# A change to a kernel

A Trainium2 kernel in raw Bass. Each change is traced through the code before it is run; then its result is given, and at the end why.

## The inputs

From the reference program:

~~~python
D_MODEL = 2048
BATCH = 1
SEQ = 512
DEPTH = 2
N_MIXERS = 2
BLOCK = 128
NEG_INF = -1e30
RMS_EPS = 1e-6
FOX_HEAD_DIM = 64
FOX_HEADS = D_MODEL // FOX_HEAD_DIM
FOX_WIDTH = FOX_HEADS * FOX_HEAD_DIM
FOX_IN = 4 * FOX_WIDTH + FOX_HEADS
SWA_HEAD_DIM = 64
SWA_Q_HEADS = D_MODEL // SWA_HEAD_DIM
SWA_KV_HEADS = SWA_Q_HEADS // 8
SWA_GROUP = SWA_Q_HEADS // SWA_KV_HEADS
SWA_WINDOW = 128
SWA_WIDTH = SWA_Q_HEADS * SWA_HEAD_DIM
SWA_KV_WIDTH = SWA_KV_HEADS * SWA_HEAD_DIM
SWA_IN = 2 * SWA_WIDTH + 2 * SWA_KV_WIDTH
ROPE_THETA = 500000.0
ROT_DIM = SWA_HEAD_DIM // 4
N_FOX_LAYERS = (DEPTH + 1) // 2
N_SWA_LAYERS = DEPTH // 2
DEPTH_2 = 1
CHUNK = 64
D_RWKV = D_MODEL // 2
D_HGRN = D_MODEL - D_RWKV
RWKV_HEAD = 64
RWKV_HEADS = D_RWKV // RWKV_HEAD
DECAY_RANK = max(32, int(round(1.8 * D_RWKV ** 0.5 / 32)) * 32)
A_RANK = max(32, int(round(1.8 * D_RWKV ** 0.5 / 32)) * 32)
VRES_RANK = max(32, int(round(1.3 * D_RWKV ** 0.5 / 32)) * 32)
HGRN_EXPAND = 128
def setup_inputs(seed=0):
    out = dict(first_inputs(seed))
    for name, value in second_inputs(seed + 1).items():
        if name != "x":
            out[name + "_2"] = value
    return out
def setup_inputs(seed=0):
    import zlib
    import numpy as np
    out = dict(_drawn_inputs(seed))
    spreads = {}
    factors = {'norm_g': 6.604,
     'swa_sinks': 34.329,
     'final_g': 2.683,
     'w_decay_up_2': 8.0,
     'a0_2': 7.577,
     'a_up_2': 2.82,
     'k_k_2': 45.332,
     'k_a_2': 6.186,
     'ln_x_w_2': 20.57,
     'ln_x_b_2': 47.664,
     'g_norm_w_2': 15.595,
     'ln_b_2': 2.809}
    for name, (base, spread) in spreads.items():
        noise = np.random.default_rng([zlib.crc32(name.encode()), seed]).standard_normal(out[name].shape)
        drawn = base * np.exp(spread * noise) if base else spread * noise
        out[name] = __import__('jax').numpy.asarray(drawn.astype(out[name].dtype))
    for name, factor in factors.items():
        out[name] = (out[name] * factor).astype(out[name].dtype)
    return out
~~~

## The kernel

This version passes the check below. Parts that the changes do not touch are left out, as marked.

~~~python
from contextlib import ExitStack
import numpy as np
import concourse.bass as bass
from concourse import mybir
F32 = mybir.dt.float32
F32R = mybir.dt.float32r
BF16 = mybir.dt.bfloat16
U8 = mybir.dt.uint8
ALU = mybir.AluOpType
ACT = mybir.ActivationFunctionType
AX_X = mybir.AxisListType.X
P = 128
D = 2048
SEQ = 512
TT = SEQ // P
KT = D // P
N = 512
HD = 64
GROUPS = D // N
GH = N // HD
HEADS = D // HD
PAIRS = HEADS // 2
# ... lines 23 to 31 left out
ROT = 8
# ... lines 33 to 42 left out
FOX0, OUT0 = 0, PAIRS
# ... lines 44 to 56 left out
WORDS = 54848
# ... lines 58 to 61 left out
def build(nc, a, out):
    with ExitStack() as ctx:
        def sb(name, shape, dt=F32):
            return ctx.enter_context(nc.sbuf_tensor(name, shape, dt))
        def sem(name):
            return ctx.enter_context(nc.semaphore(name))
# ... lines 68 to 73 left out
        mc, mc_split = twin("mc", WORDS - 32768)
        banks = [ctx.enter_context(nc.psum_tensor(f"bank{b}", [P, N], F32)) for b in range(8)]
# ... lines 76 to 84 left out
        class Carve:
            def __init__(self, region, at_=0):
                self.region, self.at = region, at_
            def __call__(self, *shape, dt=F32):
                n = int(np.prod(shape))
                words = n if dt == F32 else (n * 2 + 3) // 4
                v = self.region[:, self.at:self.at + words]
                self.at += words
                assert self.at <= self.region.shape[1], self.at
                if dt != F32:
                    v = v.bitcast(dt)
                names = "abcd"[:len(shape)]
                if len(shape) > 1:
                    v = v.rearrange(f"p ({' '.join(names)}) -> p {' '.join(names)}",
                                    **{x: s for x, s in zip(names, shape)})
                return v
# ... lines 101 to 110 left out
        eps = {e: small[:, 12 + k:13 + k] for k, e in enumerate((RMS_EPS, LN_EPS, GN_EPS, HGRN_EPS))}
        def programs():
            h_hi, h_lo = [ma_split[:, x:x + 8192].rearrange("p (k s) -> p k s", k=KT) for x in (0, 8192)]
            y_hi, y_lo = [mb_split[:, x:x + 8192].rearrange("p (k s) -> p k s", k=KT) for x in (0, 8192)]
            x_chan = mb[:, 0:8192].rearrange("p (k s) -> p k s", k=KT)
# ... lines 116 to 125 stand in the diff
            pt_at = fx.at
# ... lines 127 to 135 stand in the diff
            scratch.at = pt_at
            f0, f1, f2, f3 = [scratch(SEQ) for _ in range(4)]
            sx = Carve(area, SEQ)
            kvtok, kzs, qtok = sx(TT, N), sx(SEQ), sx(TT, N)
            sx.at += SEQ
            o_raw = qtok.rearrange("p t n -> p (t n)").rearrange("p (c s) -> p c s", c=4)
            sprob, sprobt, sgs = sx(2, 2, 2 * P), sx(2, 2, 2 * P), sx(2, SEQ)
            assert sx.at <= 8704
            rope_at = sx.at - 4 * SEQ
            kdup = sgs[:, 0, :].rearrange("p (t n) -> p t n", t=TT)
            diag = sgs[:, 1, :].rearrange("p (t n) -> p t n", t=TT)
            sx.at = 8704
# ... lines 148 to 155 left out
            junk = prob[:, 0, :]
# ... lines 157 to 159 left out
            bank_free = [sem(f"bank_free{j}") for j in range(4)]
# ... lines 161 to 163 left out
            gains_in = sem("gains_in")
            par_in, rope_in, zeroed, wfg_ready, f_done = (sem("params_in"), sem("rope_in"), sem("zeroed"), sem("w_f_scaled"),
                                                          sem("f_done"))
# ... lines 167 to 172 stand in the diff
            res_in = [sem("res_in0"), sem("res_in1")]
            x1_turned, x1_sq, x1_stored = sem("x1_turned"), sem("x1_squared"), sem("x1_stored")
            ss_ready, rstd_ready, diag_ready = sem("row_squares"), sem("rstd_ready"), sem("diag_ready")
# ... lines 176 to 181 left out
            S_BANK, T_BANK, O_BANK = (banks[4], banks[5]), banks[6], banks[7]
# ... lines 183 to 192 left out
            def products(pe, b, lhs_w, act_hi, act_lo, needs, slot0=None, tiles=range(4)):
                for kt in range(KT):
# ... lines 195 to 200 left out
                    for j in tiles:
                        c = slice(j * P, (j + 1) * P)
                        if kt == 0 and b:
                            pe.wait_ge(bank_free[j], freed(b, j))
                        if lhs_w:
                            mm = pe.matmul(banks[j][:], wh[:, c], act_hi[:, kt, :], start=(kt == 0), stop=False)
                            pe.matmul(banks[j][:], wl[:, c], act_hi[:, kt, :], start=False, stop=False)
                            last = pe.matmul(banks[j][:], wh[:, c], act_lo[:, kt, :], start=False, stop=(kt == KT - 1))
                        else:
                            mm = pe.matmul(banks[j][:], act_hi[:, kt, c], wh, start=(kt == 0), stop=False)
                            pe.matmul(banks[j][:], act_hi[:, kt, c], wl, start=False, stop=False)
                            last = pe.matmul(banks[j][:], act_lo[:, kt, c], wh, start=False, stop=(kt == KT - 1))
# ... lines 213 to 216 left out
                        yield 4 * kt + j
            def fox_scores(pe, c, k):
                n, e, b = 8 * c + k, k // TT, k % TT
# ... lines 220 to 231 stand in the diff
                pe.wait_ge(p_norm, n + 1)
                if n:
                    pe.wait_ge(t_out, n)
                for kb in range(k % TT + 1):
# ... lines 236 to 242 stand in the diff
                    pe.wait_ge(f_abs, 1)
                for t in range(TT):
                    mm = pe.transpose(O_BANK[:, t * P:(t + 1) * P], v_raw[:, t * P:(t + 1) * P], ident[:])
                mm.then_inc(v_turned, 1)
            def fox_values(pe, c):
                pe.wait_ge(t_out, 8 * c + 8)
                pe.wait_ge(v_out, c + 1)
                for kb in range(TT):
                    for e in range(2):
                        hs = slice(e * HD, (e + 1) * HD)
                        mm = pe.matmul(O_BANK[hs, kb * P:SEQ], vt[:, kb, hs], probts[e][:, kb, kb * P:SEQ],
# ... lines 254 to 261 stand in the diff
                                fox_v(pe, c)
                            if k == 9:
                                fox_values(pe, c)
                            if k < 8:
                                fox_scores(pe, c, k)
                            if 1 <= k <= 8:
                                fox_turn(pe, c, k - 1)
            def x_block(b):
                return (0, b - OUT0 - 1) if OUT0 < b <= KV else (1, b - OUT1 - 1) if OUT1 < b <= RW0 else None
            def x_turn_side(pe, b, s):
                layer, n = x_block(b)
                first = KT * layer
                if s < 2:
                    for cc in (2 * s, 2 * s + 1):
                        for t in range(TT):
                            pe.wait_ge(bank_free[t], b)
# ... lines 278 to 287 left out
            def x_turn_act(act, b, s):
# ... lines 289 to 298 left out
                elif s == 2:
                    for t in range(TT):
                        if layer + n + t:
                            act.wait_ge(x1_sq, first + 4 * n + t)
                        act.activation(junk, xb[n % 2][:, t, :], ACT.Square, accum_out=ssq[:, t, n:n + 1]).then_inc(x1_sq, 1)
                if n == 3 and s == 3:
                    act.wait_ge(ss_ready, layer + 1)
                    act.activation(root4, ss4, ACT.Sqrt, bias=eps[RMS_EPS], scale=1.0 / D).then_inc(rb_root, 1)
                if n == 3 and s == 5:
                    act.wait_ge(ss_done, layer + 2)
                    act.activation(rb, banks[4][:], ACT.Copy).then_inc(rb_ready, 1)
# ... lines 310 to 354 left out
            def swa_scores(pe, g, k):
# ... lines 356 to 362 left out
                for b in (k % TT, k % TT + 1):
# ... lines 364 to 366 left out
                    for e in range(2):
                        hs = slice(e * HD, (e + 1) * HD)
                        pe.matmul(to(b, e), qt[hs, p, b * P:(b + 1) * P], kzs[hs, k0:k1], start=False, stop=True
                                  ).then_inc(s_done, 1)
            def swa_turn(pe, g, k):
# ... lines 372 to 381 left out
                mm.then_inc(t_done, 1)
            def swa_values(pe, g, k):
                n, p, b = UNITS0 + 16 * g + k, k // TT, k % TT
                pe.wait_ge(t_out, n + 1)
                if b == 0:
                    pe.wait_ge(o_out, PAIRS + 4 * g + p)
# ... lines 388 to 401 left out
            def first_pe(pe):
                for b in range(RW0):
                    if b == 1:
                        pe.wait_ge(consts_in, CONSTS)
                    def needs(kt):
# ... lines 407 to 412 left out
                        if b in (OUT0, OUT1):
                            pe.wait_ge(y_hi_ready, KT * (b == OUT1) + kt + 1)
                            pe.wait_ge(y_lo_ready, KT * (b == OUT1) + kt + 1)
                    outp = OUT0 <= b < KV or b >= OUT1
                    by_channel = b < OUT0 or SWA0 <= b < OUT1 and (b - SWA0) % 2 == 1
                    g = (b - SWA0) // 2
                    for point in products(pe, b, by_channel, y_hi if outp else h_hi, y_lo if outp else h_lo, needs):
                        s = point // 8
                        if SWA0 <= b <= OUT1:
# ... lines 422 to 431 stand in the diff
                            swa_turn_pe(pe, g, s)
                    if b == 0:
                        pe.wait_ge(zeroed, 2)
# ... lines 435 to 437 left out
                        for kt in range(KT):
                            mm = pe.matmul(O_BANK[0:HEADS, :], w_f[:, kt, :], x_chan[:, kt, :], start=(kt == 0),
                                           stop=(kt == KT - 1))
                        mm.then_inc(f_done, 1)
            def split_act(act, s):
                if s < TOTAL_SLOTS:
# ... lines 444 to 446 left out
                    act.activation(w_high[:, s % NH, :, :], w_raw[:, s % NR, :, :], ACT.Copy).then_inc(w_hi, 1)
            def fox_step_act(act, c, k):
                n = 8 * c + k
                if k < 8:
                    nk = (k % TT + 1) * P
                    act.wait_ge(max_ready, n + 1)
                    if n >= 2:
                        act.wait_ge(t_done, n - 1)
                    act.activation(prob[:, n % 2, 0:nk], S_BANK[n % 2][:, 0:nk], ACT.Exp, bias=nmax[:, k:k + 1],
                                   accum_out=rsum[:, k:k + 1]).then_inc(p_exp, 1)
                if k == 3:
                    act.wait_ge(v_turned, c + 1)
                    act.activation(vt.rearrange("p t n -> p (t n)"), O_BANK[:], ACT.Copy).then_inc(v_out, 1)
                if 1 <= k <= 8 and k % 2:
                    fox_turn_out(act, c, k - 1)
# ... lines 462 to 467 stand in the diff
                to = probts[k // TT][:, 0:b + 1, b * P:(b + 1) * P]
                frm = T_BANK[:, 0:(b + 1) * P].rearrange("p (k q) -> p k q", q=P)
                (eng.tensor_copy(to, frm) if eng is nc.vector else eng.activation(to, frm, ACT.Copy)).then_inc(t_out, 1)
            def swa_step_act(act, g, k):
                n, p, b = UNITS0 + 16 * g + k, k // TT, k % TT
                if k < 16:
                    nk = count(b)
                    i = 2 * (n % 4)
                    act.wait_ge(max_ready, n + 2 - n % 2)
                    act.wait_ge(t_done, n - 1)
# ... lines 478 to 485 left out
                if k >= 5 and k % 4 == 1:
                    p = (k - 5) // 4
                    act.wait_ge(pv_done, HEADS + 16 * g + 4 * p + 4)
                    act.activation(o_raw[:, p, :], O_BANK[:], ACT.Copy).then_inc(o_out, 1)
            def swa_turn_out(eng, g, k):
                n, b = UNITS0 + 16 * g + k, k % TT
                nk = count(b)
                eng.wait_ge(t_done, n + 1)
                if n - UNITS0 >= 2:
                    eng.wait_ge(pv_done, HEADS + n - UNITS0 - 1)
                to, frm = sprobt[:, n % 2, :, 0:nk], two(T_BANK[:], nk)
                (eng.tensor_copy(to, frm) if eng is nc.vector else eng.activation(to, frm, ACT.Copy)).then_inc(t_out, 1)
            def swa_y_act(act, g, p):
                act.wait_ge(wy, 4 * g + p + 1)
                act.activation(y_hi[:, 4 * g + p, :], sgate[:, p, :], ACT.Copy).then_inc(y_hi_ready, 1)
# ... lines 501 to 504 left out
            def swa_turned_act(act, g):
                if g == 0:
                    act.wait_ge(x1_stored, 16 * GROUPS)
                for ct in (0, 2):
                    act.wait_ge(q_turned, 4 * g + ct + 1)
                    act.activation(qt[:, ct, :], S_BANK[0][:], ACT.Copy).then_inc(q_out[0], 1)
                act.wait_ge(k_turned, g + 1)
                act.activation(kzs[0:HD, :], T_BANK[0:HD, :], ACT.Copy).then_inc(k_out[0], 1)
            def first_act(act):
                act.wait_ge(zeroed, 1)
# ... lines 515 to 517 left out
                for b in range(RW0):
                    g = (b - SWA0) // 2
                    for s in range(BLOCK_SLOTS):
                        if b == 0:
                            for kt in ((0, 1, 2, 3) if s == 0 else (2 * s + 2, 2 * s + 3) if s < 7 else ()):
# ... lines 523 to 525 left out
                                    act.wait_ge(x_in[kt // 2], 16)
                                act.activation(h_hi[:, kt, :], x_chan[:, kt, :], ACT.Copy,
                                               scale=gains_t[:, 0, kt:kt + 1]).then_inc(h_hi_ready, 1)
                                if kt >= 3:
# ... lines 530 to 535 stand in the diff
                                if 0 <= c < PAIRS:
# ... lines 537 to 549 stand in the diff
                            if (b - SWA0) % 2 == 1 and b < OUT1:
                                if s == 1:
                                    swa_turned_act(act, g)
                                for k in swa_steps(g, s):
                                    swa_step_act(act, g, k)
                            elif g >= 1:
                                if s == 0:
                                    for p in range(4):
                                        act.wait_ge(bank_free[p], b)
# ... lines 559 to 565 left out
                    if b == 0:
                        act.wait_ge(consts_in, CONSTS)
                        act.wait_ge(ss_done, 1)
                        act.activation(rb, T_BANK[:], ACT.Sqrt, bias=eps[RMS_EPS], scale=1.0 / D).then_inc(rb_root, 1)
                    if b == KV:
                        act.wait_ge(rstd_ready, 1)
                        for t in range(TT):
                            act.wait_ge(gemm_done, 4 * b + t + 1)
                            act.activation(kvtok[:, t, :], banks[t][:], ACT.Copy, scale=rstd4[:, t:t + 1]
                                           ).then_inc(bank_free[t], 1)
                    if SWA0 <= b < OUT1 and (b - SWA0) % 2 == 0:
# ... lines 577 to 579 left out
                        for t in (0, 2):
                            act.wait_ge(gemm_done, 4 * b + t + 1)
                            act.activation(qtok[:, t, :], banks[t][:], ACT.Copy, scale=rstd8[:, t:t + 1]
                                           ).then_inc(bank_free[t], 1)
            def split_dve(dve, s):
                if s < TOTAL_SLOTS:
                    dve.wait_ge(w_hi, s + 1)
                    dve.tensor_tensor(w_low[:, s % NR, :, :], w_raw[:, s % NR, :, :], w_high[:, s % NH, :, :].bitcast(F32),
                                      ALU.subtract).then_inc(w_lo, 1)
            def fox_step_dve(dve, st, c, k):
                n = 8 * c + k
                if k < 8:
                    nk = (k % TT + 1) * P
                    dve.wait_ge(s_done, n + 1)
# ... lines 594 to 602 left out
                if k == 9:
                    dve.wait_ge(pv_done, 2 * c + 2)
                    dve.wait_ge(gate_ready, c + 1)
                    dve.tensor_tensor(gate2[:, c % 2, :], O_BANK[:], gate2[:, c % 2, :], ALU.mult).then_inc(o_out, 1)
                    dve.wait_ge(y_hi_ready, c + 1)
                    dve.tensor_tensor(y_lo[:, c, :], gate2[:, c % 2, :], y_hi[:, c, :].bitcast(F32), ALU.subtract
                                      ).then_inc(y_lo_ready, 1)
            def fox_take(dve, st, c):
                if c == 0:
                    dve.wait_ge(rb_root, 1)
                    dve.reciprocal(rb, rb).then_inc(rb_ready, 1)
# ... lines 614 to 632 stand in the diff
            def forget_dve(dve, st):
                h = slice(0, HEADS)
                dve.wait_ge(f_done, 1)
                dve.tensor_tensor(f0[h, :], O_BANK[h, :], rb[h, :], ALU.mult).then_inc(f_abs, 1)
                dve.wait_ge(f_abs, 1)
                st(dve.tensor_scalar(f0[h, :], f0[h, :], b_f[h, :], None, ALU.add))
                st(dve.tensor_scalar(f1[h, :], f0[h, :], -1.0, None, ALU.mult))
                dve.tensor_tensor(f1[h, :], f1[h, :], f0[h, :], ALU.max).then_inc(f_abs, 1)
                st(dve.tensor_scalar(f2[h, :], f0[h, :], 0.0, None, ALU.min))
# ... lines 642 to 648 stand in the diff
                sn = sin_.unsqueeze(2).broadcast_to([P, TT, heads, ROT])
                v = [r[:, 0:TT * heads * ROT].rearrange("p (t h r) -> p t h r", t=TT, h=heads) for r in ropes]
                st(dve.tensor_tensor(v[0], x1, cs, ALU.mult))
# ... lines 652 to 654 left out
                st(dve.tensor_tensor(x1, v[0], v[1], ALU.subtract))
                return dve.tensor_tensor(x2, v[2], v[3], ALU.add)
            def swa_max(dve, st, g, k):
                n, p, b = UNITS0 + 16 * g + k, k // TT, k % TT
                i = slice(2 * (n % 4), 2 * (n % 4) + 2)
                h = slice(GH * g + 2 * p, GH * g + 2 * p + 2)
                for e in range(2):
                    dve.wait_ge(s_done, UNITS0 + 2 * (n - n % 2 - UNITS0) + 4)
# ... lines 663 to 667 left out
                dve.tensor_tensor(esink[:, i], nmax2[:, i], sinkb[:, h], ALU.add).then_inc(sink_in, 1)
            def swa_step_dve(dve, st, g, k):
                n, p, b = UNITS0 + 16 * g + k, k // TT, k % TT
                i = slice(2 * (n % 4), 2 * (n % 4) + 2)
                if k < 16:
                    nk = count(b)
# ... lines 674 to 678 left out
                if k < 16:
# ... lines 680 to 683 left out
                    dve.tensor_tensor(sprob[:, n % 2, :, 0:nk], sprob[:, n % 2, :, 0:nk],
                                      rden[:, i].unsqueeze(2).broadcast_to([P, 2, nk]), ALU.mult).then_inc(p_norm, 1)
            def swa_turned_dve(dve, g):
# ... lines 687 to 692 left out
                dve.tensor_copy(kzs[HD:P, :], T_BANK[HD:P, :]).then_inc(k_out[1], 1)
            def swa_y_dve(dve, g, p):
                dve.wait_ge(o_out, PAIRS + 4 * g + p + 1)
                dve.wait_ge(wgate, 4 * g + p + 1)
                dve.tensor_tensor(sgate[:, p, :], sgate[:, p, :], o_raw[:, p, :], ALU.mult).then_inc(wy, 1)
                dve.wait_ge(y_hi_ready, KT + 4 * g + p + 1)
                dve.tensor_tensor(y_lo[:, 4 * g + p, :], sgate[:, p, :], y_hi[:, 4 * g + p, :].bitcast(F32), ALU.subtract
# ... lines 700 to 709 stand in the diff
                    g = (b - SWA0) // 2
                    for s in range(BLOCK_SLOTS):
                        if b == 0:
                            for kt in ((0, 1, 2, 3) if s == 0 else (2 * s + 2, 2 * s + 3) if s < 7 else ()):
# ... lines 714 to 716 left out
                                dve.scalar_tensor_tensor(h_lo[:, kt, :], x_chan[:, kt, :], gains_t[:, 0, kt:kt + 1],
                                                         h_hi[:, kt, :].bitcast(F32), ALU.mult, ALU.subtract
                                                         ).then_inc(h_lo_ready, 1)
                                if kt:
                                    dve.wait_ge(sq_ready, kt + 1)
# ... lines 722 to 727 stand in the diff
                            dve.tensor_tensor(w_f, w_f, gains_t[:, 0, :].unsqueeze(2).broadcast_to([P, KT, HEADS]), ALU.mult
                                              ).then_inc(wfg_ready, 1)
                            st(dve.tensor_scalar(nsinkb, sinkb, -1.0, None, ALU.mult))
                        if b == 1 and s == 0:
                            dve.wait_ge(consts_in, CONSTS)
                        if b <= OUT0 + 1:
                            for c in (b - 2, b - 1):
                                if 0 <= c < PAIRS:
# ... lines 736 to 743 left out
                        if SWA0 <= b <= OUT1:
                            if b == SWA0 and s == 0:
                                dve.wait_ge(rope_in, 32)
                                for t in range(TT):
                                    dve.wait_ge(bank_free[t], KV + 1)
# ... lines 749 to 766 left out
                        if s == BLOCK_SLOTS - 1:
                            if b < OUT0:
                                fox_take(dve, st, b)
                            elif OUT0 <= b < KV or b >= OUT1:
                                n = b - (OUT0 if b < KV else OUT1)
                                dve.wait_ge(res_in[n % 2], 16 * (n // 2 + 1 + 2 * (b >= OUT1)))
                                for t in range(TT):
                                    dve.wait_ge(gemm_done, 4 * b + t + 1)
                                    to = xb[n % 2][:, t, :]
                                    dve.tensor_tensor(to, banks[t][:], to, ALU.add).then_inc(bank_free[t], 1)
                            elif b >= SWA0 and (b - SWA0) % 2 == 0:
                                for t in (1, 3):
                                    dve.wait_ge(gemm_done, 4 * b + t + 1)
                                    dve.tensor_scalar(qtok[:, t, :], banks[t][:], rstd8[:, t:t + 1], None, ALU.mult
                                                      ).then_inc(bank_free[t], 1)
                                for t in (0, 2):
                                    dve.wait_ge(bank_free[t], b + 1)
                                for t in (1, 3):
                                    dve.wait_ge(bank_free[t], b + 1)
# ... lines 786 to 791 left out
                            elif b >= SWA0:
                                dve.wait_ge(rb_ready, 2)
                                for p in range(4):
                                    dve.wait_ge(gemm_done, 4 * b + p + 1)
                                    dve.tensor_tensor(sgate[:, p, :], banks[p][:], rb, ALU.mult).then_inc(bank_free[p], 1)
            def first_sp(sp):
# ... lines 798 to 801 left out
                for to, frm in ((ident[:], "ident"), (identb[:], "identb"), (maskb[:], "maskb"), (small[:, 12:16], "eps"),
                                (tril4[:], "tril4"), (lmaskt[:], "lmaskt")):
                    sp.dma_start(to, a[frm]).then_inc(consts_in, 16)
# ... lines 805 to 809 left out
            def first_pool(pool):
                pool.dma_start(gains_t[:], a["gains_t"]).then_inc(gains_in, 16)
                pool.wait_ge(x_in[2], 16)
                pool.dma_start(w_f, a["w_f"]).then_inc(par_in, 16)
                pool.dma_start(b_f[0:HEADS, :], a["b_f"]).then_inc(par_in, 16)
                pool.dma_start(sinkb, a["sinks"].broadcast_to([P, HEADS])).then_inc(par_in, 16)
# ... lines 816 to 828 stand in the diff
                    for t in range(TT):
                        pool.wait_ge(bank_free[t], OUT0 + n + 1)
                    pool.dma_start(x1_rows[:, :, n * N:(n + 1) * N], xb[n % 2]).then_inc(x1_stored, 16)
                    if n < 2:
# ... lines 833 to 835 left out
                        pool.dma_start(xb[n], x_rows[:, :, (n + 2) * N:(n + 3) * N]).then_inc(res_in[n], 16)
                pool.wait_ge(x1_stored, 16 * GROUPS)
                pool.wait_ge(y_lo_ready, 2 * KT)
                for n in range(2):
                    pool.dma_start(xb[n], x1_rows[:, :, n * N:(n + 1) * N]).then_inc(res_in[n], 16)
                second_params(pool)
                for n in range(GROUPS):
                    for t in range(TT):
                        pool.wait_ge(bank_free[t], OUT1 + n + 1)
                    pool.dma_start(x2_rows[:, :, n * N:(n + 1) * N], xb[n % 2]).then_inc(x1_stored, 16)
                    if n < 2:
# ... lines 847 to 849 left out
                        pool.dma_start(xb[n], x1_rows[:, :, (n + 2) * N:(n + 3) * N]).then_inc(res_in[n], 16)
# ... lines 851 to 873 left out
            raw = mb[:, t_at:t_at + 4 * (SEQ + 1)].rearrange("p (j s) -> p j s", j=4)
# ... lines 875 to 920 left out
            PART_B, CHUNKS = 8, 12
# ... lines 922 to 951 left out
            D_BANK = banks[7]
# ... lines 953 to 977 left out
            C_BANK = {name: banks[b] for name, b, _ in CHUNK if b}
# ... lines 979 to 1029 left out
            def chunk_pe(pe, u, i):
                if i < 4:
# ... lines 1032 to 1039 left out
                    for half, x in enumerate((bt, kt_)):
                        for h in range(2):
                            hs = slice(h * HD, (h + 1) * HD)
# ... lines 1043 to 1071 left out
                elif i % 3 == 1:
# ... lines 1073 to 1075 left out
                    for h in range(2):
                        hs = slice(h * HD, (h + 1) * HD)
                        mm = pe.matmul(C_BANK[f"U{c}"][:, hs], xt[:, 2 * c + h, :], r0s[:, hs], start=True, stop=True)
                    mm.then_inc(c_pe, 1)
                elif i % 3 == 2:
# ... lines 1081 to 1086 left out
                    bank = C_BANK[f"O{c}"]
                    if c:
                        pe.matmul(bank[:, 0:P], ar[:, c, 1, :], stbd, start=True, stop=False)
                    for h in range(2):
                        hs = slice(h * HD, (h + 1) * HD)
# ... lines 1092 to 1095 left out
                    if c < NCH - 1:
                        bank = C_BANK[f"S{c}"]
# ... lines 1098 to 1103 left out
            def chunk_r(pe, u, c):
                if c == 0:
                    c_wait(pe, "act", u - 1, f"R{NCH - 1}")
                bank = C_BANK[f"R{c}"]
                if c:
                    pe.matmul(bank[:, 0:P], ar[:, c, 0, :], stbd, start=True, stop=False)
                for h in range(2):
                    hs = slice(h * HD, (h + 1) * HD)
# ... lines 1112 to 1114 left out
            def hg_pe(pe, h, m):
# ... lines 1116 to 1120 left out
                if 8 <= m < 16:
# ... lines 1122 to 1125 left out
                    to, frm = four(D_BANK[:]), four(rhs)
                    if lv < LEVELS:
                        to, frm = halves(to, lv)[1], halves(frm, lv)[1]
# ... lines 1129 to 1190 left out
            def rw_act(act, st, u, k):
# ... lines 1192 to 1218 left out
                if k in (PART_B + 2, PART_B + 3):
                    to, frm = ((bt, kk), (kt_, ksh))[k - PART_B - 2]
# ... lines 1221 to 1236 left out
            def chunk_act(act, u, i):
                if 4 <= i < 13 and (i - 4) % 3 < 2:
                    lv, part = FIRST_LEVEL + (i - 4) // 3, (i - 4) % 3
                    for p in range(2):
                        name = f"{'XW'[part]}{lv}{p}"
                        c_wait(act, "pe", u, name)
                        to, frm = xw[:, 4 * p:4 * p + 4, :], four(C_BANK[name][:])
                        if part:
                            to, frm = halves(to, lv)[0], halves(frm, lv)[0]
# ... lines 1246 to 1380 left out
            def rw_dve(dve, st, u, k):
# ... lines 1382 to 1432 left out
                f3 = ft.rearrange("p (x d) -> p x d", d=HD)
# ... lines 1434 to 1508 left out
            def hg_dve(dve, st, h, m):
# ... lines 1510 to 1540 left out
                if 8 <= m < 16:
                    d_wait(dve, "hg", h, m)
                    lv, to, frm = m - 8, att, four(D_BANK[:])
                    if lv < LEVELS:
                        to, frm = halves(to, lv)[1], halves(frm, lv)[1]
# ... lines 1546 to 1699 left out
            def second_pool(pool):
# ... lines 1701 to 1724 left out
                for n in range(GROUPS):
                    if n >= 2:
                        for t in range(TT):
                            pool.wait_ge(bank_free[t], freed(OUT2 + n - 1, t))
                    pool.dma_start(xr[n % 2], x2_rows[:, :, n * N:(n + 1) * N]).then_inc(x2_in[n % 2], 16)
                    pool.dma_start(gb[n % 2], a["final_g"][:, n * N:(n + 1) * N].broadcast_to([P, N])).then_inc(x2_in[n % 2], 16)
                    if n == 1:
                        c_wait(pool, "act", UNITS - 1, f"O{NCH - 1}")
                        pool.dma_start(ln_w, a["ln"][0:1, :].broadcast_to([P, D])).then_inc(ln_in, 16)
                        pool.dma_start(ln_b, a["ln"][1:2, :].broadcast_to([P, D])).then_inc(ln_in, 16)
            def norm_pool(pool):
                pool.wait_ge(ln_in, 32)
                for t in range(TT - 1):
                    for half in range(2):
                        c = slice(half * D // 2, (half + 1) * D // 2)
                        pool.wait_ge(ln_times, 2 * t + half + 1)
                        pool.tensor_tensor(x3[:, t, c], x3[:, t, c], ln_b[:, c], ALU.add).then_inc(ln_ready, 1)
# ... lines 1742 to 1777 left out
def kernel(**inputs):
# ... lines 1779 to 1782 left out
    fw, sw, w2 = x["fox_w_in"][0], x["swa_w_in"][0], x["w_in_2"][0]
    lo, hi = 4 * RW, 4 * RW + 2 * RANK
    def blocks(w):
# ... lines 1786 to 1792 stand in the diff
        blocks(sw[:, D:D + 2 * GROUPS * HD]), blocks(np.concatenate(swa, axis=2).reshape(D, -1)),
        blocks(x["swa_w_out"][0])])
    rw = blocks(np.concatenate([w2[:, j * RW:(j + 1) * RW].reshape(D, UNITS, 1, P) for j in range(4)], axis=2).reshape(D, -1))
    hg = blocks(np.concatenate([w2[:, hi + j * RW:hi + (j + 1) * RW].reshape(D, UNITS, 1, P) for j in range(4)], axis=2
                               ).reshape(D, -1))
    rw, hg = [v.reshape(UNITS, BLOCK_SLOTS, P, 2 * N) for v in (rw, hg)]
    wa = w2[:, lo:hi].reshape(2, 8, P, P).transpose(0, 2, 1, 3).reshape(2, P, 2 * N)
# ... lines 1800 to 1802 left out
    parts += [hg[UNITS - 2], hg[UNITS - 1], blocks(x["w_out_2"][0].reshape(KT, P, D)[Y_ORDER].reshape(D, D))]
# ... lines 1804 to 1854 left out
~~~

## The check

Each version is built for the chip and then run in the instruction-level simulator with its race detector on. The run must end, and the outputs must be finite and agree with the reference within bounds. A version can fail by a data race, a semaphore race, a deadlock, NaN or inf, wrong values, a read of memory that it has not written, or a refusal by the build. The simulator fills memory that was never written with NaN and refuses most reads of bytes that still belong to an earlier tile.

## Change 1, to the kernel above

~~~diff
--- before.py
+++ after.py
@@ -116,10 +116,17 @@
             HI_AT, AREA_AT = NR * 1024, (NR + NH) * 1024
             w_raw, w_low = [m[:, 0:HI_AT].rearrange("p (s k n) -> p s k n", s=NR, k=2) for m in (mc, mc_split)]
             w_high = mc_split[:, HI_AT:AREA_AT].rearrange("p (s k n) -> p s k n", s=NH, k=2)
-            area = mc[:, AREA_AT:WORDS - 32768]
+            area, area_split = [m[:, AREA_AT:WORDS - 32768] for m in (mc, mc_split)]
             fx = Carve(area)
             rb = fx(SEQ)
-            f_c, qz, kz, vt, gate2 = fx(SEQ), fx(2, SEQ), fx(2, SEQ), fx(TT, P), fx(2, SEQ)
+            f_c = area_split[:, fx.at:fx.at + SEQ]
+            fx.at += SEQ
+            q_ones, k_sums = [area_split[:, fx.at + 2 * SEQ * i:fx.at + 2 * SEQ * (i + 1)].rearrange("p (e n) -> p e n", e=2)
+                              for i in range(2)]
+            ones_sums = area[:, fx.at:fx.at + 4 * SEQ]
+            ones_rows = ones_sums[:, 0:2 * SEQ].rearrange("p (e n) -> p e n", e=2)
+            fx.at += 4 * SEQ
+            vt, gate2 = fx(TT, P), fx(2, SEQ)
             v_raw, sig = fx(SEQ), fx(SEQ)
             p_at = fx.at
             prob = fx(2, SEQ)
@@ -127,9 +134,14 @@
             probt = fx(TT, SEQ)
             assert fx.at <= 8704
             fx.at = 8704
+            q_both, k_twice = [area_split[:, fx.at + 2 * SEQ * i:fx.at + 2 * SEQ * (i + 1)].rearrange("p (e n) -> p e n", e=2)
+                               for i in range(2)]
             xb = [fx(TT, N) for _ in range(2)]
+            q_raw32 = prob[:, 0, :]
+            fx.at += 2 * TT * ROT
+            k_raw32 = fx(SEQ)
             probts = [probt, xb[1]]
-            scratch = Carve(area, p_at)
+            scratch = Carve(area, p_at + SEQ)
             w_f = scratch(KT, HEADS)
             scratch.at = pt_at
             acc, sq = scratch(SEQ), scratch(2, SEQ)
@@ -167,6 +179,7 @@
             f_abs, f_log, fc_ready, fc_in = sem("f_abs"), sem("f_log"), sem("f_sums"), sem("f_rows_in")
             sig_done, gate_ready = sem("gate_sigmoid"), sem("gate_ready")
             v_turned, v_out = sem("v_turned"), sem("v_out")
+            qk_hi, qk_lo, qk_copied = sem("qk_high"), sem("qk_low"), sem("qk_copied")
             s_done, max_ready, p_exp, p_norm = sem("scores"), sem("row_max"), sem("p_exp"), sem("p_normed")
             t_done, t_out, pv_done, o_out = sem("p_turned"), sem("p_turned_out"), sem("values"), sem("o_out")
             y_hi_ready, y_lo_ready = sem("y_high"), sem("y_low")
@@ -220,12 +233,15 @@
                 nk = (b + 1) * P
                 bank = S_BANK[n % 2]
                 if k == 0:
-                    pe.wait_ge(bank_free[2], FOX0 + c + 1)
-                    pe.wait_ge(bank_free[3], FOX0 + c + 1)
-                    pe.wait_ge(fc_in, 32 * (c + 1))
+                    pe.wait_ge(qk_hi, 4 * c + 4)
+                    pe.wait_ge(qk_lo, 4 * c + 4)
+                    pe.wait_ge(qk_copied, 4 * c + 4)
+                    pe.wait_ge(fc_in, 64 * (c + 1))
                 if n >= 2:
                     pe.wait_ge(p_exp, n - 1)
-                pe.matmul(bank[:, 0:nk], qz[:, e, b * P:(b + 1) * P], kz[:, e, 0:nk], start=True, stop=False)
+                w = max(nk, 2 * P)
+                pe.matmul(bank[:, 0:w], q_both[:, e, b * P:(b + 1) * P], k_twice[:, e, 0:w], start=True, stop=False)
+                pe.matmul(bank[:, 0:w], q_ones[:, e, b * P:(b + 1) * P], k_sums[:, e, 0:w], start=False, stop=False)
                 pe.matmul(bank[:, nk - P:nk], identb[:], maskb[:, P:2 * P], start=False, stop=True).then_inc(s_done, 1)
             def fox_turn(pe, c, k):
                 n = 8 * c + k
@@ -236,7 +252,7 @@
                     mm = pe.transpose(T_BANK[:, kb * P:(kb + 1) * P], prob[:, n % 2, kb * P:(kb + 1) * P], ident[:])
                 mm.then_inc(t_done, 1)
             def fox_v(pe, c):
-                pe.wait_ge(bank_free[0], FOX0 + c + 1)
+                pe.wait_ge(bank_free[2], FOX0 + c + 1)
                 if c:
                     pe.wait_ge(o_out, c)
                 else:
@@ -254,8 +270,8 @@
                                        start=(kb == 0), stop=(kb == TT - 1))
                         if kb == TT - 1:
                             mm.then_inc(pv_done, 1)
-            def fox_pe_side(pe, b, s):
-                for c in (b - 2, b - 1):
+            def fox_pe_side(pe, b, s, pairs):
+                for c in pairs:
                     if 0 <= c < PAIRS:
                         for k in steps_at(c, s + 8 * (b - 1 - c)):
                             if k == 3:
@@ -422,10 +438,12 @@
                             behind = (b - SWA0) % 2 == 0 or b == OUT1
                             for k in swa_steps(g - behind, 8 * behind + s, (point % 8,)) if g >= behind else ():
                                 swa_step_pe(pe, g - behind, k)
+                        if point == 7 and b <= OUT0:
+                            fox_pe_side(pe, b, s, (b - 1,))
                         if point % 8 != 3:
                             continue
                         if b <= OUT0 + 1:
-                            fox_pe_side(pe, b, s)
+                            fox_pe_side(pe, b, s, (b - 2, b - 1) if s else (b - 2,))
                         if x_block(b):
                             x_turn_side(pe, b, s)
                         if SWA0 <= b < OUT1 and (b - SWA0) % 2 == 1 and s < 2:
@@ -462,6 +480,12 @@
                 if k == 9:
                     act.wait_ge(o_out, c + 1)
                     act.activation(y_hi[:, c, :], gate2[:, c % 2, :], ACT.Copy).then_inc(y_hi_ready, 1)
+            def fox_high(act, c):
+                for raw, to, taken in ((q_raw32, q_ones, bank_free[0]), (k_raw32, k_twice, bank_free[1])):
+                    act.wait_ge(taken, FOX0 + c + 1)
+                    for e in range(2):
+                        hs = slice(e * HD, (e + 1) * HD)
+                        act.activation(to[hs, e, :], raw[hs, :], ACT.Copy).then_inc(qk_hi, 1)
             def fox_turn_out(eng, c, k):
                 n, b = 8 * c + k, k % TT
                 eng.wait_ge(t_done, n + 1)
@@ -530,6 +554,8 @@
                                     act.wait_ge(acc_ready, kt - 2)
                                 act.activation(acc if kt == 0 else sq[:, kt % 2, :], x_chan[:, kt, :],
                                                ACT.Square).then_inc(sq_ready, 1)
+                        if 1 <= b <= OUT0 and s == 0:
+                            fox_high(act, b - 1)
                         split_act(act, BLOCK_SLOTS * b + s + LEAD)
                         if b <= OUT0 + 1:
                             for c in (b - 2, b - 1):
@@ -537,13 +563,15 @@
                                     for k in steps_at(c, s + 8 * (b - 1 - c)):
                                         fox_step_act(act, c, k)
                             if 1 <= b <= OUT0 and s == 0:
-                                act.wait_ge(bank_free[1], b)
+                                act.wait_ge(bank_free[3], b)
                                 act.activation(sig, gate2[:, (b - 1) % 2, :], ACT.Sigmoid).then_inc(sig_done, 1)
                         if b == 1 and s == 0:
                             act.wait_ge(f_abs, 2)
                             act.activation(f1[0:HEADS, :], f1[0:HEADS, :], ACT.Exp, scale=-1.0).then_inc(f_log, 1)
                             act.wait_ge(f_log, 1)
                             act.activation(f1[0:HEADS, :], f1[0:HEADS, :], ACT.Ln, bias=1.0).then_inc(f_log, 1)
+                            act.wait_ge(fc_ready, 1)
+                            act.activation(f_c[0:HEADS, :], f0[0:HEADS, :], ACT.Copy).then_inc(f_log, 1)
                         if x_block(b):
                             x_turn_act(act, b, s)
                         if SWA0 <= b <= OUT1:
@@ -614,19 +642,24 @@
                     dve.wait_ge(rb_ready, 1)
                 dve.wait_ge(gemm_done, 4 * c + 1)
                 if c:
-                    dve.wait_ge(v_turned, c)
-                dve.tensor_tensor(v_raw, banks[0][:], rb, ALU.mult).then_inc(bank_free[0], 1)
+                    dve.wait_ge(s_done, 8 * c)
+                    dve.wait_ge(t_done, 8 * c - 1)
+                dve.scalar_tensor_tensor(q_raw32, banks[0][:], 0.125, rb, ALU.mult, ALU.mult).then_inc(bank_free[0], 1)
                 dve.wait_ge(gemm_done, 4 * c + 2)
-                dve.tensor_tensor(gate2[:, c % 2, :], banks[1][:], rb, ALU.mult).then_inc(bank_free[1], 1)
+                dve.tensor_tensor(k_raw32, banks[1][:], rb, ALU.mult).then_inc(bank_free[1], 1)
                 dve.wait_ge(gemm_done, 4 * c + 3)
                 if c:
-                    dve.wait_ge(s_done, 8 * c)
-                st(dve.tensor_tensor(kz[0:HD, 0, :], banks[2][0:HD, :], rb[0:HD, :], ALU.mult))
-                dve.tensor_tensor(kz[HD:P, 1, :], banks[2][HD:P, :], rb[HD:P, :], ALU.mult).then_inc(bank_free[2], 1)
+                    dve.wait_ge(v_turned, c)
+                dve.tensor_tensor(v_raw, banks[2][:], rb, ALU.mult).then_inc(bank_free[2], 1)
                 dve.wait_ge(gemm_done, 4 * c + 4)
-                st(dve.scalar_tensor_tensor(qz[0:HD, 0, :], banks[3][0:HD, :], 0.125, rb[0:HD, :], ALU.mult, ALU.mult))
-                dve.scalar_tensor_tensor(qz[HD:P, 1, :], banks[3][HD:P, :], 0.125, rb[HD:P, :], ALU.mult, ALU.mult
-                                         ).then_inc(bank_free[3], 1)
+                dve.tensor_tensor(gate2[:, c % 2, :], banks[3][:], rb, ALU.mult).then_inc(bank_free[3], 1)
+            def fox_low(dve, c):
+                for i, (raw, high, to) in enumerate(((q_raw32, q_ones, q_both), (k_raw32, k_twice, k_sums))):
+                    for e in range(2):
+                        hs = slice(e * HD, (e + 1) * HD)
+                        at = slice((1 - e) * HD, (2 - e) * HD) if to is q_both else hs
+                        dve.wait_ge(qk_hi, 4 * c + 2 * i + e + 1)
+                        dve.tensor_tensor(to[at, e, :], raw[hs, :], high[hs, e, :].bitcast(F32), ALU.subtract).then_inc(qk_lo, 1)
             def fox_gate(dve, c):
                 dve.wait_ge(sig_done, c + 1)
                 dve.tensor_tensor(gate2[:, c % 2, :], gate2[:, c % 2, :], sig, ALU.mult).then_inc(gate_ready, 1)
@@ -642,7 +675,9 @@
                 st(dve.memset(f3[h, :], 1.0))
                 dve.wait_ge(f_log, 2)
                 st(dve.tensor_tensor(f2[h, :], f1[h, :], f2[h, :], ALU.subtract))
-                dve.tensor_tensor_scan(f_c[h, :], f3[h, :], f2[h, :], 0.0, ALU.mult, ALU.add).then_inc(fc_ready, 1)
+                dve.tensor_tensor_scan(f0[h, :], f3[h, :], f2[h, :], 0.0, ALU.mult, ALU.add).then_inc(fc_ready, 1)
+                dve.wait_ge(f_log, 3)
+                dve.tensor_tensor(f_c[HEADS:2 * HEADS, :], f0[h, :], f_c[h, :].bitcast(F32), ALU.subtract).then_inc(fc_ready, 1)
             def rope(dve, st, x, heads):
                 x1, x2 = x[:, :, :, 0:ROT], x[:, :, :, ROT:2 * ROT]
                 cs = cos_.unsqueeze(2).broadcast_to([P, TT, heads, ROT])
@@ -700,10 +735,9 @@
                                   ).then_inc(y_lo_ready, 1)
             def first_dve(dve, st):
                 dve.memset(ones[:], 1.0).then_inc(zeroed, 1)
-                st(dve.memset(kz, 0.0))
-                st(dve.memset(qz, 0.0))
-                st(dve.memset(qz[HD:HD + 1, 0, :], 1.0))
-                dve.memset(qz[0:1, 1, :], 1.0).then_inc(zeroed, 1)
+                st(dve.memset(ones_sums, 0.0))
+                st(dve.memset(ones_rows[HD:HD + 2, 0, :], 1.0))
+                dve.memset(ones_rows[0:2, 1, :], 1.0).then_inc(zeroed, 1)
                 split_dve(dve, 0)
                 dve.wait_ge(gains_in, 16)
                 for b in range(RW0):
@@ -722,6 +756,8 @@
                                     if kt >= 2:
                                         dve.wait_ge(acc_ready, kt - 1)
                                     dve.tensor_tensor(acc, acc, sq[:, kt % 2, :], ALU.add).then_inc(acc_ready, 1)
+                        if 1 <= b <= OUT0 and s == 0:
+                            fox_low(dve, b - 1)
                         split_dve(dve, BLOCK_SLOTS * b + s + LEAD)
                         if b == 0 and s == 4:
                             dve.wait_ge(par_in, 16 * 3)
@@ -816,13 +852,22 @@
                 pool.dma_start(cos_, a["cos"]).then_inc(rope_in, 16)
                 pool.dma_start(sin_, a["sin"]).then_inc(rope_in, 16)
                 x_rows, x1_rows, x2_rows = [a[k].rearrange("(t p) n -> p t n", p=P) for k in ("x", "x1", "x2")]
-                pool.dma_start(xb[0], x_rows[:, :, 0:N]).then_inc(res_in[0], 16)
-                pool.wait_ge(fc_ready, 1)
+                pool.wait_ge(fc_ready, 2)
                 for c in range(PAIRS):
                     if c:
                         pool.wait_ge(s_done, 8 * c)
-                    pool.dma_start(kz[HD:HD + 1, 0, :], f_c[2 * c:2 * c + 1, :]).then_inc(fc_in, 16)
-                    pool.dma_start(kz[0:1, 1, :], f_c[2 * c + 1:2 * c + 2, :]).then_inc(fc_in, 16)
+                    for e in range(2):
+                        for i in range(2):
+                            row, frm = (1 - e) * HD + i, HEADS * i + 2 * c + e
+                            pool.dma_start(k_sums[row:row + 1, e, :], f_c[frm:frm + 1, :]).then_inc(fc_in, 16)
+                    for raw, to, taken in ((q_raw32, q_both, bank_free[0]), (k_raw32, k_twice, bank_free[1])):
+                        pool.wait_ge(taken, FOX0 + c + 1)
+                        for e in range(2):
+                            hs = slice(e * HD, (e + 1) * HD)
+                            at = slice((1 - e) * HD, (2 - e) * HD) if to is k_twice else hs
+                            pool.tensor_copy(to[at, e, :], raw[hs, :]).then_inc(qk_copied, 1)
+                pool.wait_ge(s_done, 8 * PAIRS)
+                pool.dma_start(xb[0], x_rows[:, :, 0:N]).then_inc(res_in[0], 16)
                 pool.wait_ge(pv_done, HEADS)
                 pool.dma_start(xb[1], x_rows[:, :, N:2 * N]).then_inc(res_in[1], 16)
                 for n in range(GROUPS):
@@ -1786,7 +1831,7 @@
         k, n = w.shape
         v = w.reshape(KT // 2, 2, P, n // N, N).transpose(3, 0, 2, 1, 4)
         return v.reshape(-1, P, 2 * N)
-    pair = [fw[:, j * D:(j + 1) * D].reshape(D, PAIRS, 1, P) for j in (2, 3, 1, 0)]
+    pair = [fw[:, j * D:(j + 1) * D].reshape(D, PAIRS, 1, P) for j in range(4)]
     swa = [sw[:, j:j + D].reshape(D, GROUPS, 1, N) for j in (0, D + 2 * GROUPS * HD)]
     w1 = np.concatenate([
         blocks(np.concatenate(pair, axis=2).reshape(D, -1)), blocks(x["fox_w_out"][0]),
~~~

### Trace

1. The diff, hunk by hunk.
- Carve: `area_split` added; `f_c`, `q_ones`, `k_sums`, `q_both`, `k_twice` are views of it. `ones_sums` and `ones_rows` are `area` views over `q_ones`/`k_sums`. `q_raw32` aliases `prob[:, 0, :]`; `k_raw32` is new; `w_f` moves up by `SEQ`.
- Semaphores `qk_hi`, `qk_lo`, `qk_copied` added.
- `fox_scores`: new waits, `fc_in` 64 per pair, two matmuls of width `w`.
- `fox_v` waits on `bank_free[2]`; `fox_pe_side` takes `pairs`; pair b-1's slot 0 moves to point 7.
- ACT: `fox_high`, sigmoid waits on `bank_free[3]`, Copy `f0` to `f_c`.
- DVE: `fox_take` reordered to q, k, v, gate in banks 0 to 3; `fox_low`; scan into `f0`; low part into `f_c[32:64]`; memsets.
- POOL: four row DMAs and four `tensor_copy` per pair; `xb[0]` load delayed.
- Host: `pair` order becomes `range(4)`.

2. Layout, in words of `area`. `rb` 0-512, `f_c` 512-1024, `q_ones` 1024-2048, `k_sums` 2048-3072, `vt` 3072, `gate2` 3584, `v_raw` 4608, `sig` 5120, `prob` 5632-6656, `probt` 6656-8704, as before. `q_both` is 8704-9728 and `k_twice` 9728-10752, together `xb[0]`. `xb[1]` ends at 12800, 64 words are skipped, and `k_raw32` is 12864-13376. The `sx` carve from 8704, `NR` and `NH` are left out, so the region limit cannot be checked. `w_f` (512 words) lies at 6144, which is `prob[:, 1]`, and is clear of `q_raw32` at 5632.

3. Do the products still give q·k plus the forget sum? Head e=0: `q_both` rows 0:64 hold q high (POOL) and rows 64:128 q low (`at` = 64:128). `k_twice` holds k high in both halves, ACT on `hs` and POOL on the other. The first matmul gives qh·kh + ql·kh. `q_ones` rows 0:64 hold q high, rows 64-65 ones, the rest zero. `k_sums` rows 0:64 hold k low, rows 64-65 take `f_c` rows 2c and 32+2c, the rest zero. The second matmul adds qh·kl + f_hi + f_lo. For e=1 the halves mirror, with rows 0-1. The host order q, k, v, gate matches banks 0 to 3, the inverse of the old (2, 3, 1, 0). `w` = 256 at b=0 writes columns 128:256 that Exp, reading `0:nk`, never takes; 256 and 512 fit one bank.

4. Counts. Per pair `qk_hi` rises by 4, `qk_lo` by 4, `qk_copied` by 4, `fc_in` by 4×16 = 64. For c=0, 7 and 15 PE waits for 4/4/4/64, 32/32/32/512 and 64/64/64/1024, each the full total. Pair c+1's DMAs wait for `s_done` 8(c+1), so no later DMA can fill an earlier count. `fox_low` waits for 4c+1 to 4c+4, in ACT's issue order q0, q1, k0, k1.

5. Write-after-read on the four operand views. PE reads them for pair c-1 until `s_done` 8c. `fox_take(c)` waits for `s_done` 8c and then raises `bank_free[0]`, which ACT and POOL both wait on; DVE's `fox_low` follows in its own stream behind `qk_hi`. ACT, POOL, DVE and the DMAs write disjoint partition ranges. The `xb[0]` load waits for `s_done` 128, after the last read.

6. `q_raw32` against `prob[:, 0]`. The write in `fox_take(c)` waits for `t_done` 8c-1, that is transposes up to n=8c-2, the last even unit. The next Exp into slot 0 is n=8c; it waits for `max_ready`, behind `s_done` 8c+1, behind the three `qk_*` totals, so every read of `q_raw32` has ended. `k_raw32` is rewritten after `s_done` 8c, which lies behind the same totals for pair c-1.

7. Deadlock in block 1, slot 0? ACT runs `fox_high(0)` on `bank_free[0..1]` ≥ 1, raised at the end of block 0, then Exp, Ln, a wait on `fc_ready` 1, and the Copy. DVE's `forget_dve` scans after `f_log` 2 and waits for `f_log` 3. POOL waits for `fc_ready` 2, and PE waits for `fc_in` 64 as before. The call site of `forget_dve` and `steps_at` are left out. If DVE finishes `forget_dve` in block 0, it needs ACT's `f_log` 3, and ACT first needs `bank_free[0]` from `fox_take(0)`; the old code had the same dependence through `act.wait_ge(bank_free[1], b)` before `f_log`, so the printed waits add no new cycle. Moving PE's step to point 7 lets kt 0 and 1 of block b run first; those need only `bank_free` and weight slots.

8. `f0` reuse. The scan overwrites `f0`, last read by the `f2` min under `st`. ACT reads it after `fc_ready` 1, and DVE reads `f_c[0:32]` after `f_log` 3. `f0` lies in `probt`, first rewritten after `t_done` 1, behind `fc_in`.

9. Operand legality. The subtract into `f_c[32:64]` has both inputs at partition 0 and the output at 32. `fox_low` has both inputs at `hs`. The Trainium skill, "VectorE: DVE Perf Modes", has the back end compare the start partitions of the SBUF inputs only, and these agree. POOL touches no PSUM. Its copies into `k_twice` shift by 64 partitions, while the Trainium skill, "GPSIMD Engine Reference", gives each core its own 16 partitions for ordinary compute; it does not say whether such a copy is refused. The row DMAs are float32r to float32r on the POOL queue.

10. Who writes the bytes under the name PE reads? `q_ones` and `k_sums` are read as `area_split` (float32r, going by `.bitcast(F32)`) matmul operands. Their ones and zero rows are written only by `dve.memset(ones_sums, 0.0)` and the `ones_rows` memsets, through the float32 `area` name. `twin` makes two tensors over one region, with its body left out. In the printed old code each split operand (`h_hi`, `h_lo`, `y_hi`, `y_lo`, `w_high`, `w_low`) is written under its split name before PE reads it. Here rows 66:128 of `q_ones[:, 0]` and `k_sums[:, 0]`, rows 64-65 of `q_ones[:, 0]`, and their e=1 mirrors are never written under it. Ordering holds through `pe.wait_ge(zeroed, 2)`. The first `q_ones`/`k_sums` matmul, at n=0, reads all 128 partitions, so it reads bytes whose last writer is the other tensor. The simulator refuses most reads of bytes that belong to another tile.

11. Weighing. The counts, orderings and arithmetic close. Two points stay open: the partition-shifted POOL copy, where a refusal by the build is possible but not shown, and the constant rows of step 10, met on every schedule at the first score. The author named separate float32 views for the memsets on purpose, which suggests the twin may tolerate it; the values 0 and 1 are exact in either format. The printed lines still show a read under a name that never wrote those bytes, and that ranks first. The forecast is a refused read at the second matmul of unit 0.

Verdict before the run: it reads memory that it has not written, or goes out of bounds (chance of passing: 42 in 100).

### Result

The version read memory that it had not written, or went out of bounds.

~~~text
RuntimeError: Attempt to read data for sbuf tensor mc_split (id: 11) accessed memory that's potentially conflicting with
  - mc (line 69, 
~~~

## Trying a fix

Step 10 found this: `mc_split` (id 11) is PE's name for `q_ones` and `k_sums`; the conflicting `mc` (line 69, where the message is cut) is the name of the `ones_sums` and `ones_rows` memsets. The constants must be rewritten under the split name before `zeroed` reaches 2.

~~~diff
--- before.py
+++ after.py
@@ -124,5 +124,5 @@
             q_ones, k_sums = [area_split[:, fx.at + 2 * SEQ * i:fx.at + 2 * SEQ * (i + 1)].rearrange("p (e n) -> p e n", e=2)
                               for i in range(2)]
-            ones_sums = area[:, fx.at:fx.at + 4 * SEQ]
+            ones_sums, ones_split = [m[:, fx.at:fx.at + 4 * SEQ] for m in (area, area_split)]
             ones_rows = ones_sums[:, 0:2 * SEQ].rearrange("p (e n) -> p e n", e=2)
             fx.at += 4 * SEQ
@@ -738,5 +738,6 @@
                 st(dve.memset(ones_sums, 0.0))
                 st(dve.memset(ones_rows[HD:HD + 2, 0, :], 1.0))
-                dve.memset(ones_rows[0:2, 1, :], 1.0).then_inc(zeroed, 1)
+                st(dve.memset(ones_rows[0:2, 1, :], 1.0))
+                dve.tensor_tensor(ones_split, ones_sums, ones_sums, ALU.mult).then_inc(zeroed, 1)
                 split_dve(dve, 0)
                 dve.wait_ge(gains_in, 16)
~~~

The multiply leaves 0 and 1 unchanged, covers both operand views under `mc_split`, and copies the in-place form that `w_low` over `w_raw` already uses. `zeroed` still ends at 2, now behind the conversion, and no space is added. The remaining risks are a fault hidden behind the first score: the shifted POOL copies, a race on an operand row, or the left-out region and helper lines. Passing is more likely than not. Chance of passing: 77 in 100.

The patched version passed the check.

The run confirms that converting the constants under `mc_split` satisfies the check; the patched version was not run on a chip. The multiply rewrites the same 0 and 1 in the same bytes before the scores, so it only quiets the check, at the price of one more DVE instruction. "must be rewritten" is too strong: by the rule below, a first write under the split name would also do. The change is kept whole.

## Why change 1 failed

Bytes that a matmul reads under one twin's name must last have been written under that name, however well the two accesses are ordered. The rule follows from the message together with the passing run. Before the change, `qz` and `kz` were set and read under `area` alone. By the code only the checker objects: the twins share bytes, and `pe.wait_ge(zeroed, 2)` orders the constants before the scores.

The trace in hindsight. Step 10 decided it: it found the rows of `q_ones` and `k_sums` written only through `area`, although the body of `twin` is left out. One clause of step 7 is false: kt 0 and 1 do not need only `bank_free` and weight slots, since point 7 also serves b = `OUT0`, where `needs` waits on `y_hi_ready` and `y_lo_ready`; this had no part in the failure. Its words "`fc_in` 64 as before" are also wrong: the old wait for pair 0 was 32. In step 3 the new host order is the plain order 0 to 3, not the inverse of (2, 3, 1, 0). It does match the banks as step 3 says. Neither slip touches the forecast. Steps 2 and 7 rested on left-out lines (`NR`, `NH`, the call site of `forget_dve`, `steps_at`). Step 11's guess that "the twin may tolerate it" is settled: the simulator refuses the read. The second suspect, the GpSimd copies into `k_twice` shifted by 64 partitions, stands unchanged in the patched version. The build and the simulator accept them, which settles nothing about the chip. The pass also shows that `k_raw32` fits the region and that step 7's waits complete in the simulator.

To carry over. When a change moves an operand to the other of two tensors laid over one SBUF region, list the last writer of every row that the instruction reads, including constant rows set once by `memset`. Check that each last writer uses the name under which the bytes are read.
